# A change to a kernel

A Trainium2 kernel in raw Bass. Each change is traced through the code before it is run; then its result is given, and at the end why.

## The inputs

From the reference program:

~~~python
D_MODEL = 1024
BATCH = 1
SEQ = 256
DEPTH = 2
N_A = DEPTH // 2
N_B = DEPTH - N_A
Q_BLOCK = 128
RMS_EPS = 1e-6
FOX_HEADS = 16
FOX_HEAD_DIM = D_MODEL // FOX_HEADS
FOX_WIDTH = FOX_HEADS * FOX_HEAD_DIM
MLA_HEADS = 16
MLA_NOPE = 64
MLA_ROPE = 32
MLA_V = 64
KV_RANK = 4 * MLA_V
Q_RANK = 12 * MLA_V
ROPE_THETA = 10000.0
D_FF = ((8 * D_MODEL // 3 + 255) // 256) * 256
DEPTH_2 = 1
CHUNK = 64
N_MEM = 256
EPS = 1e-6
SB_HEADS = 8
SB_HEAD_DIM = 64
SB_WIDTH = SB_HEADS * SB_HEAD_DIM
SB_Q_BLOCK = 128
GDN_HEADS = 4
GDN_HEAD_DIM = 128
GDN_WIDTH = GDN_HEADS * GDN_HEAD_DIM
CONV_WIDTH = 4
X_HEADS = 4
X_HEAD_DIM = D_MODEL // X_HEADS
PEER_HEADS = 8
PEER_KEYS = 128
PEER_EXPERTS = PEER_KEYS * PEER_KEYS
PEER_TOPK = 16
PEER_QDIM = 256
PEER_TOKEN_BLOCK = 128
IN_SPLIT_SIZES = (SB_WIDTH, SB_WIDTH, SB_WIDTH, GDN_WIDTH, GDN_WIDTH, GDN_WIDTH, GDN_WIDTH,
                  GDN_HEADS, GDN_HEADS, D_MODEL, D_MODEL)
_drawn_inputs = setup_inputs
def setup_inputs(seed=0):
    out = dict(first_inputs(seed))
    for name, value in second_inputs(seed + 1).items():
        if name != "x":
            out[name + "_2"] = value
    return out
def setup_inputs(seed=0):
    import zlib
    import numpy as np
    out = dict(_drawn_inputs(seed))
    spreads = {}
    factors = {'kv_norm': 4.293,
     'ckv_norm': 3.917,
     'cq_norm': 5.163,
     'gdn_norm_g_2': 4.373,
     'g_cross_2': 6.994,
     'g_mem_2': 6.084,
     'g_final_2': 8.03,
     'g_peer_2': 8.0}
    for name, (base, spread) in spreads.items():
        noise = np.random.default_rng([zlib.crc32(name.encode()), seed]).standard_normal(out[name].shape)
        drawn = base * np.exp(spread * noise) if base else spread * noise
        out[name] = __import__('jax').numpy.asarray(drawn.astype(out[name].dtype))
    for name, factor in factors.items():
        out[name] = (out[name] * factor).astype(out[name].dtype)
    return out
~~~

## The kernel

This version passes the check below. Parts that the changes do not touch are left out, as marked.

~~~python
from contextlib import ExitStack, contextmanager
import numpy as np
import concourse.bass as bass
from concourse import mybir
F32, F32R, U32, I32 = mybir.dt.float32, mybir.dt.float32r, mybir.dt.uint32, mybir.dt.int32
ALU, ACT = mybir.AluOpType, mybir.ActivationFunctionType
AX = mybir.AxisListType.X
ds = bass.ds
P = 128
NT = 2
S = NT * P
D = 1024
# ... lines 13 to 21 left out
TOPK, PH = 16, 8
PICKS = TOPK * PH
RING = 16
# ... lines 25 to 70 left out
class Tally:
# ... lines 72 to 74 left out
    def add(self, sem, n=1):
# ... lines 76 to 79 left out
    def due(self, sem):
        fixed = self.base.get(sem, 0) + self.local.get(sem, 0)
        per = self.per.get(sem.name, 0) if self.i is not None else 0
        return self.i * per + fixed if per else fixed
    def next(self, sem, n=1):
        self.add(sem, n)
        return self.due(sem)
# ... lines 87 to 98 left out
def program(nc, a, out, per_iter):
    with ExitStack() as ctx:
        def sb(name, shape, dt=F32):
            return ctx.enter_context(nc.sbuf_tensor(name, shape, dt))
        sems = {}
        def sem(name):
            if name not in sems:
                sems[name] = ctx.enter_context(nc.semaphore(name))
            return sems[name]
# ... lines 108 to 115 left out
        ps = ctx.enter_context(nc.psum_tensor("ps", [P, 8, 512], F32))
        CT = sb("CT", [P, NCONST])
        SLOT, SLOTR = zip(*(twin(f"SLOT{s}", [P, 4096]) for s in range(4)))
        H = sb("H", [P, NT, D])
        XS = sb("XS", [P, NT, D])
        XT, XTR = twin("XT", [P, KC, S])
        XT2, XT2R = twin("XT2", [P, KC, S])
        V = sb("V", [P, NT, D])
        OT, OTR = twin("OT", [P, KC, S])
        ROWG = sb("ROWG", [P, D])
        GCOL = sb("GCOL", [P, P])
        WF, WFR = twin("WF", [P, KC, 16])
        SS = sb("SS", [P, 16])
        RS = sb("RS", [P, 16])
        BF = sb("BF", [P, 16])
        SM = sb("SM", [P, 64])
        def const(name, rows=P):
            o, w = _COLS[name]
            return CT[0:rows, o:o + w]
        IDENT = const("ident")
# ... lines 136 to 168 left out
        CQHL = (halves(13408, 6, S), halves(7424, 6, S))
# ... lines 170 to 200 left out
        PALL, PTALL = (arena(0, D), arena(6624, D)), (arena(2048, KC, P), arena(5600, KC, P))
# ... lines 202 to 214 left out
        BV, PAF, PBF = arena(3008, NT, 16), arena(3104, NT, 16), arena(3136, NT, 16)
        OH = arena(3300, NT, 256)
# ... lines 217 to 222 stand in the diff
        HELD = [AR[:, 4150:4150 + KC * P], CT[:, 2304:2304 + KC * P]]
        PAIR = [SLOT[j // 2][:, (j % 2) * 2 * D:(j % 2 + 1) * 2 * D] for j in range(4)]
        PAIR += [AR[:, 7960 + 2 * D * j:7960 + 2 * D * (j + 1)] for j in range(5)]
        PAIR += [XS[:].rearrange("p a b -> p (a b)"), CT[:, 256:256 + 2 * D]]
        LATE = len(PAIR)
# ... lines 228 to 233 stand in the diff
        GZ, GL, GG = (view(SMALL[:, 16 + 8 * n_:24 + 8 * n_], NT, 4) for n_ in range(3))
        RAW, EX = SMALL[:, 40:72], SMALL[:, 72:104]
# ... lines 236 to 241 stand in the diff
        used = [sem(f"slot_used{s}") for s in range(4)]
        raw_here = [sem(f"raw_here{s}") for s in range(4)]
        split = [sem("pair_split"), sem("pair_split"), sem("split2"), sem("split3")]
        weight_high = sem("weight_high")
        ring_used = [sem(f"ring_used{j}") for j in range(RING)]
        gathered = [sem(f"gathered{j}") for j in range(RING)]
# ... lines 248 to 252 left out
        def outer(x, n):
            return x.rearrange("p (o m) -> p o m", o=1).to_broadcast([x.shape[0], n, x.shape[1]])
# ... lines 255 to 261 stand in the diff
            return view(x[:], KC, 512)[:, 4 * q:4 * q + 4, :]
        def u_row(j):
            return PAIR[j][:, 0:D]
        def square(t, c):
            return XT[:, 4 * t + 2 * c:4 * t + 2 * c + 2, :].rearrange("p a b -> p (a b)")
        def v_row(j):
            return PAIR[j][:, D:2 * D]
# ... lines 269 to 283 left out
        def _(sp):
            T = Tally(sp, "sp", per_iter)
            def fill(s, *pairs, arrival=here):
                sp.wait_ge(used[s], T.due(used[s]))
# ... lines 288 to 292 left out
            def row_gain(src):
                sp.wait_ge(sem("rowg_used"), T.due(sem("rowg_used")))
                sp.dma_start(ROWG[:], src.to_broadcast([P, D])).then_inc(sem("rowg_here"), 16)
# ... lines 296 to 336 left out
            sp.dma_start(IDENT, a["consts"][:, 0:P]).then_inc(sem("ident_here"), 16)
            for t in range(NT):
                sp.dma_start(H[:, t, :], x_in[:, t, :]).then_inc(sem(f"x_here{t}"), 16)
# ... lines 340 to 342 left out
            for q in range(4):
                ks = slice(2 * q, 2 * q + 2)
# ... lines 345 to 350 left out
            def pair(i):
                w = slot(i % 2, 2, KC, P)
# ... lines 353 to 359 stand in the diff
            wo = a["fox_w_o"][0]
            for i in range(2, PAIRS):
# ... lines 362 to 364 left out
                if i < 6:
                    s, ks = 2 + (i - 2) // 2, slice(i % 2 * 4, i % 2 * 4 + 4)
                    if i % 2 == 0:
                        sp.wait_ge(used[s], T.due(used[s]))
# ... lines 369 to 388 left out
            sp.wait_ge(sem("kept"), T.due(sem("kept")))
# ... lines 390 to 399 left out
            sp.wait_ge(sem("kept"), T.due(sem("kept")))
# ... lines 401 to 406 left out
            sp.wait_ge(sem("kept"), T.due(sem("kept")))
# ... lines 408 to 410 left out
            sp.wait_ge(used[0], T.due(used[0]))
# ... lines 412 to 434 left out
            sp.wait_ge(used[1], T.due(used[1]))
# ... lines 436 to 444 left out
            sp.dma_start(y[:, 0, :], H[:, 0, :]).then_inc(sem("out_done"), 16)
            sp.wait_ge(sem("result"), 2)
            sp.dma_start(y[:, 1, 0:512], H[:, 1, 0:512]).then_inc(sem("out_done"), 16)
            sp.wait_ge(sem("last_result"), 1)
            sp.dma_start(y[:, 1, 512:], H[:, 1, 512:]).then_inc(sem("out_done"), 16)
            sp.wait_ge(sem("out_done"), 16 * 3)
        @block.tensor
        def _(pe):
            T = Tally(pe, "pe", per_iter)
            pending = []
            def first(ins):
                if pending:
                    ins.then_inc(pending.pop(0), 1)
            def take(*banks):
                for b in banks:
                    pe.wait_ge(free["v"][b], T.due(free["v"][b]))
                    pe.wait_ge(free["a"][b], T.due(free["a"][b]))
# ... lines 462 to 468 left out
            def group(outp, pairs):
                pairs = list(pairs)
# ... lines 471 to 676 left out
            def logits_back():
                evacuated(4)
                take(5)
                for t in range(NT):
                    m = pe.transpose(ps[:, 5, 16 * t:16 * t + 16], CUMT[:, t * P:(t + 1) * P], IDENT[0:16, 0:16])
# ... lines 682 to 688 stand in the diff
                m = group(ps[:, 4, 16:32], [(const("upto"), LF[:, 1, :]), (const("ones"), LF[:, 0, :])])
                m.then_inc(full["v"][4], 1)
# ... lines 691 to 784 left out
            for t in range(NT):
# ... lines 786 to 791 left out
                if t == 0:
                    evacuated(4)
                    take(5)
                    pe.matmul(ps[:, 5, 0:S], const("rot"), KRT, start=True, stop=True).then_inc(full["v"][5], 1)
# ... lines 796 to 808 left out
            def mla_proj(grown=False, s=0):
# ... lines 810 to 817 left out
                for hh in range(2):
                    pairs = [thirds(lambda h: w[h][:, k, P * hh:P * hh + P], lambda h: CQHL[h][:, k, :]) for k in range(6)]
                    m = grown_group(ps[:, 0, hh * S:(hh + 1) * S], pairs) if grown else group(ps[:, 0, hh * S:(hh + 1) * S], sum(pairs, []))
# ... lines 821 to 823 left out
            def mla_scores(i):
                evacuated(0, 6)
                for hh in range(2):
                    take(1 + hh)
                    first(pe.matmul(ps[:, 1 + hh, 0:P], QT[:, hh, 0:P], KT[:, hh, 0:P], start=True, stop=True))
# ... lines 829 to 835 stand in the diff
            mla_proj(s=3)
            attend(0, turn_before=False)
            assert not pending
            with T.loop("mla", PAIRS // 2 - 1) as i:
                for n_, s in enumerate((0, 3)):
# ... lines 841 to 843 left out
                    assert not pending
# ... lines 845 to 867 left out
            for t in range(NT):
                take(6 + t)
                grown_group(ps[:, 6 + t, :], [[(cols(XT, t, k), slot(2, KC, 512)[:, k, :])] for k in range(KC)]).then_inc(full["v"][6 + t], 1)
# ... lines 871 to 880 left out
            def sb_sums():
                for hh in range(2):
# ... lines 883 to 888 left out
                    group(o_[:, S:3 * P], [(const("from_"), k_[:, S:3 * P])]).then_inc(full["v"][3 + hh], 1)
# ... lines 890 to 981 left out
            for n_ in range(4):
# ... lines 983 to 986 left out
                pe.matmul(ps[:, b, :], const("ones"), SQ[:, 2 * n_:2 * n_ + 2, :], start=True, stop=True).then_inc(full["v"][b], 1)
# ... lines 988 to 1202 left out
            def tile_query(t, banks):
# ... lines 1204 to 1207 left out
                for q in range(2):
                    take(4 + q)
                    group(ps[:, 4 + q, 0:P], ((PW[:, q, k, :], XT[:, k, own]) for k in range(KC))).then_inc(full["a"][4 + q], 1)
# ... lines 1211 to 1242 left out
            def query(q, held=False):
# ... lines 1244 to 1249 left out
                group(ps[:, 4 + q, 0:S], ((w[:, k, :], XT[:, k, :]) for k in range(KC))).then_inc(full["a"][4 + q], 1)
# ... lines 1251 to 1265 left out
            def mix_v(t, places, closing=False):
                for j in places:
                    pe.wait_ge(sem("diag_ready"), T.next(sem("diag_ready")))
                    for c in range(2):
                        b = 2 * t + c
                        m = pe.matmul(ps[:, b, :], DIAG[:, j, :], v_row(j)[:, c * 512:(c + 1) * 512], start=False, stop=closing)
                        if c == 0:
                            first(m)
                        if closing:
                            m.then_inc(full["v"][b], 1)
                            T.add(free["v"][b])
                    if not closing:
# ... lines 1278 to 1284 stand in the diff
                    mix_v(0, FOURS[0])
                query(0, held=first_head)
                if not first_head:
                    mix_v(0, FOURS[0])
                query(1, held=first_head)
                mix_v(0, FOURS[1])
                match(held=first_head)
                for places in FOURS[2:]:
                    mix_v(0, places)
                for places in FOURS:
                    mix_v(1, places)
                assert not pending
            head(True)
            with T.loop("peer", PH - 2) as i:
                head()
            for places in FOURS:
                mix_v(0, places)
# ... lines 1302 to 1309 stand in the diff
            chain = sem("act_chain")
            spare = []
            def signal(name):
                spare.append(len(spare) % 64)
                act.copy(ASCR[:, spare[-1]:spare[-1] + 1], CT[:, 0:1]).then_inc(sem(name) if isinstance(name, str) else name, 1)
            def root(n=NT):
                act.wait_ge(sem("rms_ready"), T.next(sem("rms_ready")))
                act.activation(RS[:, 0:n], RS[:, 0:n], ACT.Sqrt).then_inc(sem("rstd_ready"), 1)
# ... lines 1318 to 1343 left out
            def high_dn(b):
                act.wait_ge(raw_here[2 + b], T.next(raw_here[2 + b], 16))
                act.wait_ge(sem(f"dn_used{b}"), T.due(sem(f"dn_used{b}")))
# ... lines 1347 to 1367 left out
            def ffn(l):
# ... lines 1369 to 1391 left out
                for t in range(NT):
                    for c in range(2):
                        act.wait_ge(sem("grown"), T.next(sem("grown")))
                        m = act.activation(XS[:, t, c * 512:(c + 1) * 512], H[:, t, c * 512:(c + 1) * 512], ACT.Square,
                                           accum_out=SS[:, 10 + NT * c + t:11 + NT * c + t])
                m.then_inc(sem("squared"), 1)
# ... lines 1398 to 1402 left out
            act.activation(XS[:, 1, :], H[:, 1, :], ACT.Square, accum_out=SS[:, 1:2]).then_inc(sem("squared"), 1)
            root()
            act.wait_ge(sem("ident_here"), T.next(sem("ident_here"), 16))
            for credit in (free["a"][3], free["a"][5], free["a"][2], *ring_used):
# ... lines 1407 to 1413 stand in the diff
            def fox_copy(h):
                act.wait_ge(full["a"][0], T.next(full["a"][0]))
                act.copy(QT[64:80, 0, :], IDENT[64:80, ds(h + 64, 1)].to_broadcast([16, S]))
                act.copy(QT[0:16, 1, :], IDENT[0:16, ds(h + 1, 1)].to_broadcast([16, S]))
# ... lines 1418 to 1427 left out
            for i in range(PAIRS):
# ... lines 1429 to 1431 left out
                if i == PAIRS - 1:
                    act.wait_ge(sem("rms_ready"), T.next(sem("rms_ready")))
                    act.activation(RS[:, 14:16], RS[:, 14:16], ACT.Sqrt).then_inc(sem("memory_scalar"), 1)
# ... lines 1435 to 1437 left out
                if i in (4, 5):
# ... lines 1439 to 1441 left out
                    m = act.activation(XS[:, t, :], MEM[:, t, :], ACT.Square, accum_out=SS[:, 14 + t:15 + t])
                    if t == 1:
                        m.then_inc(sem("squared"), 1)
# ... lines 1445 to 1448 left out
            for g in range(4):
                act.wait_ge(sem("norm_low"), T.next(sem("norm_low")))
# ... lines 1451 to 1457 stand in the diff
            act.copy(KRT, ps[:, 4, 0:S]).then_inc(free["a"][4], 1)
            for t in range(NT):
                act.wait_ge(full["a"][t], T.next(full["a"][t]))
# ... lines 1461 to 1467 stand in the diff
                    act.wait_ge(full["a"][b], T.next(full["a"][b]))
                    act.copy(KVA[:, t, 384 * c:384 * c + 384], ps[:, b, 0:384]).then_inc(free["a"][b], 1)
            signal("kva_ready")
# ... lines 1471 to 1550 left out
            for t in range(NT):
                act.wait_ge(full["a"][6 + t], T.next(full["a"][6 + t]))
                act.activation(V[:, t, 512:], ps[:, 6 + t, :], ACT.Silu).then_inc(free["a"][6 + t], 1)
# ... lines 1554 to 1598 left out
            act.wait_ge(raw_here[1], T.due(raw_here[1]) + 16)
# ... lines 1600 to 1622 left out
            def last_weights():
                act.wait_ge(sem("sums_turned"), T.next(sem("sums_turned")))
                for h in range(D // XD):
                    half = PALL[1][:, h * S:(h + 1) * S]
# ... lines 1627 to 1643 left out
            def root_of(t):
                act.wait_ge(sem("rms_ready"), T.next(sem("rms_ready")))
                act.activation(RS[:, t:t + 1], RS[:, t:t + 1], ACT.Sqrt).then_inc(sem("rstd_ready"), 1)
# ... lines 1647 to 1649 left out
            def gate_exp(t):
                act.wait_ge(sem("best_ready"), T.next(sem("best_ready")))
                act.activation(GX[:, t, :], BV[:, t, :], ACT.Exp, bias=NB[:, t:t + 1], accum_out=GS[:, t:t + 1]).then_inc(sem("gate_exp"), 1)
# ... lines 1653 to 1656 left out
            def diagonals(t, places):
                act.wait_ge(sem("av_ready"), T.next(sem("av_ready")))
                for j in places:
                    act.activation(DIAG[:, j, :], IDENT, ACT.Copy, scale=AV[:, t, j:j + 1]).then_inc(sem("diag_ready"), 1)
# ... lines 1661 to 1680 left out
            def head(first_head=False):
                query_copy(0)
                if first_head:
                    weigh(0, between=lambda: query_copy(1), groups=FOURS[1:])
# ... lines 1685 to 1690 left out
            with T.loop("peer", PH - 2) as i:
                head()
            weigh(0)
# ... lines 1694 to 1701 stand in the diff
            act.wait_ge(sem("gained_half"), 1)
            act.wait_ge(sem("last_root"), 1)
            act.activation(H[:, 1, 0:512], V[:, 0, 0:512], ACT.Copy, scale=RS[:, 1:2]).then_inc(sem("result"), 1)
        @block.gpsimd
        def _(pool):
# ... lines 1707 to 1745 left out
            pool.tensor_copy(MEM_PARTS[0][:], XT[:]).then_inc(sem("pool_high"), 1)
# ... lines 1747 to 1754 left out
            pairs = a["peer_uv"]
            def gather(t, first=False):
                for j in range(RING):
                    if j == 0 or first and j == TOPK // 2:
                        pool.wait_ge(sem("expert_ready"), T.next(sem("expert_ready")))
                    if j == LATE and first:
# ... lines 1761 to 1769 stand in the diff
            chain = sem("dve_chain")
            TT, TS, STT = dve.tensor_tensor, dve.tensor_scalar, dve.scalar_tensor_tensor
            def settled(*banks):
                for b in banks:
                    dve.wait_ge(free["v"][b], T.due(free["v"][b]))
            def rstd(width, n):
                TS(RS[:, 0:n], SS[:, 0:n], 1.0 / width, EPS, ALU.mult, ALU.add).then_inc(chain, 1)
                dve.wait_ge(chain, T.next(chain))
                dve.reciprocal(RS[:, 0:n], RS[:, 0:n]).then_inc(sem("rms_ready"), 1)
                dve.wait_ge(sem("rstd_ready"), T.next(sem("rstd_ready")))
            spare = []
            def signal(name):
                spare.append(34 + len(spare) % 24)
                dve.tensor_copy(SM[:, spare[-1]:spare[-1] + 1], SM[:, 33:34]).then_inc(sem(name), 1)
# ... lines 1784 to 1792 left out
            def scale_rows(dst, src, w):
                for c0 in range(0, w, 512):
                    part = slice(c0, min(c0 + 512, w))
# ... lines 1796 to 1817 left out
            def value(c, t, b=None):
                b = 2 * c + t if b is None else b
                dve.wait_ge(full["v"][b], T.next(full["v"][b]))
                dve.tensor_copy(V[:, t, c * 512:(c + 1) * 512], ps[:, b, :]).then_inc(free["v"][b], 1)
# ... lines 1822 to 1826 left out
            def ffn_residual():
                for t in range(NT):
                    for c in range(2):
                        b = 2 * t + c
                        dve.wait_ge(full["v"][b], T.next(full["v"][b]))
                        half = H[:, t, c * 512:(c + 1) * 512]
                        TT(half, half, ps[:, b, :], ALU.add).then_inc(free["v"][b], 1)
# ... lines 1834 to 1836 left out
                dve.wait_ge(sem("squared"), T.next(sem("squared")))
            def residual(banks_of=lambda c, t: 2 * c + t, order=None):
                for c in range(2):
                    for t in range(NT):
                        b = banks_of(c, t)
                        dve.wait_ge(full["v"][b], T.next(full["v"][b]))
                        half = H[:, t, c * 512:(c + 1) * 512]
                        TT(half, half, ps[:, b, :], ALU.add).then_inc(free["v"][b], 1)
# ... lines 1845 to 1919 left out
            for t in range(NT):
                dve.wait_ge(sem(f"x_here{t}"), T.next(sem(f"x_here{t}"), 16))
                if t == 0:
                    STT(XS[:, t, :], H[:, t, :], 1.0, H[:, t, :], ALU.mult, ALU.mult, accum_out=SS[:, t:t + 1]).then_inc(chain, 1)
                    dve.wait_ge(chain, T.next(chain))
            dve.wait_ge(sem("squared"), T.next(sem("squared")))
            TS(RS[:, 0:NT], SS[:, 0:NT], 1.0 / D, EPS, ALU.mult, ALU.add).then_inc(chain, 1)
            dve.wait_ge(chain, T.next(chain))
            dve.reciprocal(RS[:, 0:NT], RS[:, 0:NT]).then_inc(sem("rms_ready"), 1)
            dve.wait_ge(sem("rstd_ready"), T.next(sem("rstd_ready")))
            scale_rows(XS, H, D)
            dve.wait_ge(full["v"][7], T.next(full["v"][7]))
# ... lines 1932 to 1938 stand in the diff
                    dve.wait_ge(weight_high, T.next(weight_high))
# ... lines 1940 to 1959 left out
            absolute(LF2[:], LF[:]).then_inc(sem("absz_ready"), 1)
# ... lines 1961 to 1967 stand in the diff
            low_pair(1)
# ... lines 1969 to 1971 left out
            T.add(free["v"][4])
            dve.wait_ge(full["v"][5], T.next(full["v"][5]))
# ... lines 1974 to 1980 stand in the diff
                    dve.wait_ge(full["v"][1 + hh], T.next(full["v"][1 + hh]))
                    STT(LG[:, hh, 0:P], ps[:, 1 + hh, 0:P], CQ[:, 0, ds(i * 2 + hh, 1)], CAUSAL[:, P:2 * P], ALU.add, ALU.add)
                    STT(LG[:, hh, P:3 * P], ps[:, 1 + hh, P:3 * P], CQ[:, 1, ds(i * 2 + hh, 1)], CAUSAL, ALU.add, ALU.add).then_inc(free["v"][1 + hh], 1)
# ... lines 1984 to 1990 left out
            for i in range(PAIRS):
# ... lines 1992 to 1995 left out
                if i == PAIRS - 2:
                    dve.wait_ge(sem("squared"), T.next(sem("squared")))
                    TS(RS[:, 14:16], SS[:, 14:16], 1.0 / D, EPS, ALU.mult, ALU.add).then_inc(chain, 1)
                    dve.wait_ge(chain, T.next(chain))
                    dve.reciprocal(RS[:, 14:16], RS[:, 14:16]).then_inc(sem("rms_ready"), 1)
# ... lines 2001 to 2012 left out
            TS(ang, posf, const("inv_freq"), None, ALU.mult).then_inc(chain, 1)
            dve.wait_ge(chain, T.next(chain))
            MAGIC = 12582912.0
            for n_, quarter in ((0, 0.25), (1, 0.0)):
# ... lines 2017 to 2023 left out
                STT(x, k, -PI_PARTS[0], ang, ALU.mult, ALU.add).then_inc(chain, 1)
                dve.wait_ge(chain, T.next(chain))
                STT(x, k, -PI_PARTS[1], x, ALU.mult, ALU.add).then_inc(chain, 1)
                dve.wait_ge(chain, T.next(chain))
                STT(x, k, -PI_PARTS[2], x, ALU.mult, ALU.add).then_inc(chain, 1)
                dve.wait_ge(chain, T.next(chain))
                TS(x, x, quarter * TWO_PI, 3.1415925, ALU.add, ALU.min).then_inc(chain, 1)
# ... lines 2031 to 2037 stand in the diff
            dve.tensor_copy(TABQ[64:96, 0, :], COS[64:96])
            dve.tensor_copy(TABQ[0:32, 1, :], COS[0:32])
            TS(TABQ[96:P, 0, :], SIN[96:P], const("sign")[96:P], None, ALU.mult)
            TS(TABQ[32:64, 1, :], SIN[32:64], const("sign")[32:64], None, ALU.mult).then_inc(chain, 1)
# ... lines 2042 to 2050 left out
            T.add(free["v"][5])
            settled(5)
# ... lines 2053 to 2061 stand in the diff
                dve.wait_ge(sem("high_ready"), T.next(sem("high_ready")))
                low(view(SLOTR[s][:, 0:6 * 2 * P], 6, 2 * P), view(SLOT[s][:, 0:6 * 2 * P], 6, 2 * P), Q_HIGH[s]).then_inc(split[s], 1)
            low_queries(0)
            values(lambda c, t: 4 + 2 * c + t)
            for g in range(3):
                dve.wait_ge(sem("norm_high"), T.next(sem("norm_high")))
                for k in (2 * g, 2 * g + 1):
                    m = STT(CQHL[1][:, k, :], ps[:, g, k % 2 * S:k % 2 * S + S], gcol("cq", k, 1), CQHL[0][:, k, :].bitcast(F32), ALU.mult, ALU.subtract)
# ... lines 2070 to 2076 left out
            def mla_scores():
                for hh in range(2):
                    dve.wait_ge(full["v"][1 + hh], T.next(full["v"][1 + hh]))
                    STT(LG[:, hh, 0:P], ps[:, 1 + hh, 0:P], MLA_SCALE, CAUSAL[:, P:2 * P], ALU.mult, ALU.add)
                    STT(LG[:, hh, P:3 * P], ps[:, 1 + hh, P:3 * P], MLA_SCALE, CAUSAL, ALU.mult, ALU.add).then_inc(free["v"][1 + hh], 1)
# ... lines 2082 to 2102 left out
            gained_rows(H).then_inc(chain, 1)
# ... lines 2104 to 2106 left out
            for t in range(NT):
                dve.wait_ge(full["v"][6 + t], T.next(full["v"][6 + t]))
                dve.tensor_copy(V[:, t, 0:512], ps[:, 6 + t, :]).then_inc(free["v"][6 + t], 1)
# ... lines 2110 to 2117 left out
            def sb_keep():
                for hh in range(2):
# ... lines 2120 to 2123 left out
                    TT(PT[:, hh, 0:384], PT[:, hh, 0:384], const("sb_keep"), ALU.mult).then_inc(sem("keep_ready"), 1)
# ... lines 2125 to 2169 left out
            STT(GG, GZ, -1.0, outer(AEXP, NT), ALU.mult, ALU.mult).then_inc(chain, 1)
# ... lines 2171 to 2188 left out
            for t in range(NT):
                dve.wait_ge(full["v"][2 + t], T.next(full["v"][2 + t]))
                TT(view(DEC[:, t, :], GH, P), outer(const("dmask"), GH), view(ps[:, 2 + t, :], GH, P), ALU.subtract).then_inc(sem("dec_ready"), 1)
# ... lines 2192 to 2220 left out
            for t in range(NT):
# ... lines 2222 to 2225 left out
                TT(view(UI[:, t, :], GH, P), outer(IDENT, GH), view(UI[:, t, :], GH, P), ALU.subtract).then_inc(chain, 1)
                dve.wait_ge(chain, T.next(chain))
            for lev in range(1, 6):
# ... lines 2229 to 2235 left out
                if lev == 3:
                    dve.wait_ge(sem("decays_ready"), T.next(sem("decays_ready")))
                    STT(G[:, 0:4, :], G[:, 0:4, :], float(P) ** -0.5, SQ[:, 4:8, :], ALU.mult, ALU.mult).then_inc(chain, 1)
# ... lines 2239 to 2262 left out
            for c in range(4):
# ... lines 2264 to 2283 left out
                half = slice(c // 2 * 512, c // 2 * 512 + 512)
                TT(MG[:, c % 2, half], ps[:, c, :], GT[0][:, c % 2, half], ALU.mult).then_inc(free["v"][c], 1)
# ... lines 2286 to 2289 left out
            dve.tensor_reduce(SS[:, 0:8], VN[:].rearrange("p t (h d) -> p (t h) d", h=GH), AX, ALU.add).then_inc(chain, 1)
# ... lines 2291 to 2296 left out
            TT(OI[:], OI[:], V[:, :, 512:], ALU.mult).then_inc(chain, 1)
# ... lines 2298 to 2304 left out
            def gated_up(t, c):
                b = 4 + 2 * t + c
                half = XS[:, t, c * 512:(c + 1) * 512]
                dve.wait_ge(full["v"][b], T.next(full["v"][b]))
                TT(half, ps[:, b, :], half, ALU.mult).then_inc(free["v"][b], 1)
# ... lines 2310 to 2320 left out
            def mixed(t):
                for c in range(2):
                    b = 2 + c
                    dve.wait_ge(full["v"][b], T.next(full["v"][b]))
                    half = H[:, t, c * 512:(c + 1) * 512]
                    TT(half, half, ps[:, b, :], ALU.add).then_inc(free["v"][b], 1)
# ... lines 2327 to 2345 left out
            def mem_values(c, t):
                b = 6 - 2 * c + t
                dve.wait_ge(full["v"][b], T.next(full["v"][b]))
                dve.tensor_copy(V[:, t, c * 512:(c + 1) * 512], ps[:, b, :]).then_inc(free["v"][b], 1)
# ... lines 2350 to 2383 left out
            def grown(t, c, b):
                dve.wait_ge(full["v"][b], T.next(full["v"][b]))
                half = H[:, t, c * 512:(c + 1) * 512]
                TT(half, half, ps[:, b, :], ALU.add).then_inc(free["v"][b], 1)
# ... lines 2388 to 2390 left out
            def tile_norm(t, banks):
                own = slice(t, t + 1)
                TT(SS[:, own], SS[:, 10 + t:11 + t], SS[:, 12 + t:13 + t], ALU.add).then_inc(chain, 1)
                dve.wait_ge(chain, T.next(chain))
                TS(RS[:, own], SS[:, own], 1.0 / D, EPS, ALU.mult, ALU.add).then_inc(chain, 1)
                dve.wait_ge(chain, T.next(chain))
                dve.reciprocal(RS[:, own], RS[:, own]).then_inc(sem("rms_ready"), 1)
                dve.wait_ge(sem("rstd_ready"), T.next(sem("rstd_ready")))
                for c in range(2):
                    half = slice(c * 512, c * 512 + 512)
                    TS((XS, V)[t][:, t, half], H[:, t, half], RS[:, own], None, ALU.mult).then_inc(sem("xs_ready"), 1)
                for g, b in enumerate(banks):
                    dve.wait_ge(full["v"][b], T.next(full["v"][b]))
                    TT(XT[:, 4 * g:4 * g + 4, t * P:(t + 1) * P], view(ps[:, b, :], 4, P), inner(gcol("peer", 4 * g, 4), P), ALU.mult).then_inc(free["v"][b], 1)
                    T.add(free["v"][b])
            def tile_rows(t):
                STT(V[:, t, :], H[:, t, :], RS[:, t:t + 1], ROWG[:], ALU.mult, ALU.mult).then_inc(chain, 1)
# ... lines 2408 to 2414 left out
            grown(0, 1, 5).then_inc(chain, 1)
# ... lines 2416 to 2425 left out
            def route(t, ready=False, by_halves=False):
# ... lines 2427 to 2457 left out
                def experts(k0, k1, last=True):
# ... lines 2459 to 2480 left out
                    dve.tensor_reduce(PBF[:, t, own], view(OH[:, 1, 0:16 * n], n, 16), AX, ALU.add).then_inc(chain, 1)
                    dve.wait_ge(chain, T.next(chain))
                    STT(PAF[:, t, own], PAF[:, t, own], float(P), PBF[:, t, own], ALU.mult, ALU.add).then_inc(chain, 1)
                    dve.wait_ge(chain, T.next(chain))
                    dve.tensor_copy(IX[:, t, own], PAF[:, t, own]).then_inc(sem("expert_ready"), 1)
# ... lines 2486 to 2498 left out
            def dots(t, places, last=True):
                for j in places:
                    dve.wait_ge(gathered[j], T.next(gathered[j], 16))
# ... lines 2502 to 2518 left out
            def unit(t, between=None, groups=FOURS, opened=False):
                if not opened:
                    opening(t, groups[0])
                for g, places in enumerate(groups[1:], 1):
# ... lines 2523 to 2526 left out
            def grown_half(t, c):
# ... lines 2528 to 2534 stand in the diff
            def root_from(t, total):
                TS(RS[:, t:t + 1], total, 1.0 / D, EPS, ALU.mult, ALU.add).then_inc(chain, 1)
                dve.wait_ge(chain, T.next(chain))
                dve.reciprocal(RS[:, t:t + 1], RS[:, t:t + 1]).then_inc(sem("rms_ready"), 1)
            def finish_first():
                halves_ = [grown_half(0, c) for c in range(2)]
                for c, half in enumerate(halves_):
                    m = STT(square(0, c), half, 1.0, half, ALU.mult, ALU.mult, accum_out=SS[:, 4 + c:5 + c])
                m.then_inc(chain, 1)
                dve.wait_ge(chain, T.next(chain))
                TT(SS[:, 6:7], SS[:, 4:5], SS[:, 5:6], ALU.add).then_inc(chain, 1)
                dve.wait_ge(chain, T.next(chain))
                root_from(0, SS[:, 6:7])
                dve.wait_ge(sem("rstd_ready"), T.next(sem("rstd_ready")))
# ... lines 2549 to 2567 stand in the diff
            tile_rows(0)
            dots(0, FOURS[0][0:2], last=False)
            grown(1, 1, 7).then_inc(chain, 1)
# ... lines 2571 to 2573 left out
            signal("rowg_used")
            opening(0, FOURS[0], dotted=2)
# ... lines 2576 to 2580 left out
            route(1)
            with T.loop("peer", PH - 2) as i:
# ... lines 2583 to 2588 stand in the diff
PER_ITER = {
    "sp:ffn0": dict(slot_used0=1, slot_used1=1, slot_used2=1, slot_used3=1),
    "sp:mla": dict(slot_used0=1, slot_used1=2, slot_used3=1),
    "sp:ffn1": dict(slot_used0=1, slot_used1=1, slot_used2=1, slot_used3=1),
    "sp:sb": dict(slot_used0=1, slot_used1=1),
# ... lines 2594 to 2631 left out
def kernel(**inputs):
# ... lines 2633 to 2635 left out
    arrays, aps = {}, {}
# ... lines 2637 to 2648 left out
    by_head = np.asarray(inputs["w_pq_2"])[0].reshape(KC, P, PH, 2, P).transpose(2, 1, 3, 0, 4)
    arrays["in_w_pq_by_head"] = np.ascontiguousarray(by_head.reshape(PH, P, 2 * KC * P))
    arrays["in_peer_uv"] = np.concatenate([np.asarray(inputs["peer_u_2"])[0], np.asarray(inputs["peer_v_2"])[0]], 1)
    for name, v in arrays.items():
        aps[name[3:]] = nc.dram_tensor(name, v.shape, mybir.dt.from_np(v.dtype), kind="ExternalInput").ap()
# ... lines 2654 to 2659 stand in the diff
~~~

## The check

Each version is built for the chip and then run in the instruction-level simulator with its race detector on. The run must end, and the outputs must be finite and agree with the reference within bounds. A version can fail by a data race, a semaphore race, a deadlock, NaN or inf, wrong values, a read of memory that it has not written, or a refusal by the build. The simulator fills memory that was never written with NaN and refuses most reads of bytes that still belong to an earlier tile.

## Change 1, to the kernel above

~~~diff
--- before.py
+++ after.py
@@ -217,6 +217,7 @@
         GX, AX_, NB = arena(4000, NT, TOPK), arena(4032, NT, TOPK), arena(4064, NT)
         GS, GR = arena(4068, NT), arena(4072, NT)
         DOT, AV = arena(4080, NT, TOPK), arena(4112, NT, TOPK)
+        CLOSED = [39, 22]
         DIAG = arena(5600, RING, P)
         SUBK = arena(7650, 2, P)
         PW = view(XT2[:].rearrange("p a b -> p (a b)"), 2, KC, P)
@@ -228,6 +229,7 @@
         PAIR += [SLOT[2 + j // 2][:, (j % 2) * 2 * D:(j % 2 + 1) * 2 * D] for j in range(4)] + [OT[:].rearrange("p a b -> p (a b)")]
         TIX, BP, PA, PB = (sb(n_, s_, U32) for n_, s_ in (("TIX", [P, NT, 2, 16]), ("BP", [P, NT, 16]), ("PA", [P, NT, 16]), ("PB", [P, NT, 16])))
         IX = sb("IX", [P, NT, TOPK], U32)
+        IXP = sb("IXP", [P, 2, 4], U32)
         BA, BT, BE = sb("BA", [P, NT, 8]), sb("BT", [P, NT, 4]), sb("BE", [P, NT, 4])
         SMALL = sb("SMALL", [P, 128])
         GSM, AEXP, GDNG = SMALL[:, 0:8], SMALL[:, 8:12], SMALL[:, 12:13]
@@ -236,6 +238,8 @@
         PSCR = sb("PSCR", [P, 16])
         ASCR = sb("ASCR", [P, 64])
         POSI = sb("POSI", [P, S], I32)
+        FOX_GCOL, FOX_LOGF, FOX_CUMT = 1, 2, 3
+        MLA_ANGLE, MLA_KROPE, MLA_KVA = 1, 2, 3
         full = {r: [sem(f"full_{r}{b}") for b in range(8)] for r in "va"}
         free = {r: [sem(f"free_{r}{b}") for b in range(8)] for r in "va"}
         here = [sem(f"slot_here{s}") for s in range(4)]
@@ -255,7 +259,8 @@
         def hd(X, t, h):
             return X[:, t, h * P:(h + 1) * P]
         FOURS = [range(4 * g, 4 * g + 4) for g in range(4)]
-        LAST = FOURS[:3] + [range(12, 14), range(14, 15), range(15, 16)]
+        LAST = FOURS[:3] + [range(12, 14), range(14, 16)]
+        PARTED = range(12, 16)
         def columns(x, g):
             return view(x[:], KC, 512)[:, :, g % 2 * S:g % 2 * S + S]
         def chunks(x, q):
@@ -353,7 +358,7 @@
                 fill(i % 2, (w[:, 0], rows(fw, i * P, i * P + P)), (w[:, 1], rows(fw, D + i * P, D + i * P + P)))
             pair(0)
             pair(1)
-            sp.wait_ge(sem("cumt_ready"), 1)
+            sp.wait_ge(sem("fox_gates"), FOX_CUMT)
             sp.wait_ge(sem("pads_ready"), 1)
             sp.dma_start(KT[64:80, 0, :], CUMT).then_inc(sem("negcum_here"), 16)
             sp.dma_start(KT[0:16, 1, :], CUMT).then_inc(sem("negcum_here"), 16)
@@ -682,7 +687,7 @@
                 m.then_inc(full["v"][5], 1)
                 T.add(free["v"][5])
             def summed():
-                pe.wait_ge(sem("logf_ready"), T.next(sem("logf_ready")))
+                pe.wait_ge(sem("fox_gates"), FOX_LOGF)
                 pe.wait_ge(sem("const_here"), T.next(sem("const_here"), 32))
                 take(4)
                 group(ps[:, 4, 0:16], [(const("upto"), LF[:, 0, :])])
@@ -829,7 +834,7 @@
                     pe.matmul(ps[:, 1 + hh, P:3 * P], QT[:, hh, P:S], KT[:, hh, :], start=True, stop=True).then_inc(full["v"][1 + hh], 1)
                     T.add(free["v"][1 + hh])
             mla_proj(grown=True)
-            pe.wait_ge(sem("krope_ready"), T.next(sem("krope_ready")))
+            pe.wait_ge(sem("mla_keys"), MLA_KROPE)
             evacuated(4, 5, 6, 7)
             mla_scores(0)
             assert not pending
@@ -1278,7 +1283,7 @@
                         m.then_inc(ring_used[j], 1)
             take(0, 1, 2, 3)
             for b in range(4):
-                first(pe.matmul(ps[:, b, :], const("zero"), XT[:, 0:2, :], start=True, stop=False))
+                first(pe.matmul(ps[:, b, :], IDENT, H[:, b // 2, b % 2 * 512:b % 2 * 512 + 512], start=True, stop=False))
             assert not pending
             def head(first_head=False):
                 if first_head:
@@ -1302,8 +1307,10 @@
             for b in range(2):
                 pe.matmul(ps[:, b, 0:1], const("zero"), XT[:, 0, 0:1], start=False, stop=True).then_inc(full["v"][b], 1)
                 T.add(free["v"][b])
-            mix_v(1, range(TOPK - 1))
-            mix_v(1, range(TOPK - 1, TOPK), closing=True)
+            mix_v(1, range(PARTED[0]))
+            for j in PARTED:
+                pe.wait_ge(sem(f"last_v{j}"), 16)
+                mix_v(1, range(j, j + 1), closing=(j == PARTED[-1]))
         @block.scalar
         def _(act):
             T = Tally(act, "act", per_iter)
@@ -1407,7 +1414,7 @@
                 signal(credit)
             act.wait_ge(sem("wf_here"), 16)
             act.copy(WFH, WF[:]).then_inc(sem("norm_high"), 1)
-            act.wait_ge(sem("gcol_ready"), 1)
+            act.wait_ge(sem("fox_gates"), FOX_GCOL)
             high_norm(XHL[0], "attn0")
             act.wait_ge(sem("absz_ready"), T.next(sem("absz_ready")))
             softplus_part(LF2[:]).then_inc(sem("ln_ready"), 1)
@@ -1451,7 +1458,7 @@
                 for k in (2 * g, 2 * g + 1):
                     m = act.activation(XT[:, k, :], ps[:, g, k % 2 * S:k % 2 * S + S], ACT.Copy, scale=gcol("attn1", k, 1))
                 m.then_inc(free["a"][g], 1)
-            act.wait_ge(sem("angle_ready"), T.next(sem("angle_ready")))
+            act.wait_ge(sem("mla_keys"), MLA_ANGLE)
             act.activation(COS, ANG[:, 0, :], ACT.Sin)
             act.activation(SIN, ANG[:, 1, :], ACT.Sin).then_inc(sem("sin_ready"), 1)
             act.wait_ge(full["a"][4], T.next(full["a"][4]))
@@ -1461,7 +1468,7 @@
                 act.copy(KVA[:, t, 0:KVR], ps[:, t, 0:KVR]).then_inc(free["a"][t], 1)
             signal("kva_ready")
             root()
-            act.wait_ge(sem("kva_used"), T.next(sem("kva_used")))
+            act.wait_ge(sem("mla_keys"), MLA_KVA)
             for t in range(NT):
                 for c in range(2):
                     b = (2, 3, 6, 7)[2 * t + c]
@@ -1694,8 +1701,8 @@
             weigh(1, between=lambda: root_of(0), groups=LAST)
             act.activation(ASCR[:, 0:1], CT[:, 0:1], ACT.Sqrt)
             for c, part in ((0, slice(0, 512)), (1, slice(256, 512))):
-                act.wait_ge(sem("grown"), T.next(sem("grown")))
-                m = act.activation(square(1, c)[:, part], H[:, 1, c * 512:(c + 1) * 512][:, part], ACT.Square, accum_out=SS[:, 2 * c:2 * c + 1])
+                act.wait_ge(full["v"][2 + c], CLOSED[c])
+                m = act.activation(square(1, c)[:, part], ps[:, 2 + c, part], ACT.Square, accum_out=SS[:, 2 * c:2 * c + 1])
             m.then_inc(sem("squared"), 1)
             act.wait_ge(sem("rms_ready"), T.next(sem("rms_ready")))
             act.activation(RS[:, 1:2], RS[:, 1:2], ACT.Sqrt).then_inc(sem("last_root"), 1)
@@ -1761,9 +1768,24 @@
                         pool.wait_ge(sem("co_used"), 1)
                     pool.wait_ge(ring_used[j], T.next(ring_used[j]))
                     pool.indirect_dma_start(PAIR[j], None, pairs, bass.IndirectOffsetOnAxis(IX[:, t, j:j + 1], 0)).then_inc(gathered[j], 16)
+            def last_gather(t):
+                pool.wait_ge(sem("expert_ready"), T.next(sem("expert_ready")))
+                for j in range(RING):
+                    pool.wait_ge(ring_used[j], T.next(ring_used[j]))
+                    if j in PARTED:
+                        continue
+                    pool.indirect_dma_start(PAIR[j], None, pairs, bass.IndirectOffsetOnAxis(IX[:, t, j:j + 1], 0)).then_inc(gathered[j], 16)
+                pool.wait_ge(sem("expert_ready"), T.next(sem("expert_ready")))
+                for n_, j in enumerate(PARTED):
+                    pool.indirect_dma_start(u_row(j), None, a["peer_rows"], bass.IndirectOffsetOnAxis(IXP[:, 0, n_:n_ + 1], 0)).then_inc(gathered[j], 16)
+                for n_, j in enumerate(PARTED):
+                    pool.indirect_dma_start(v_row(j), None, a["peer_rows"], bass.IndirectOffsetOnAxis(IXP[:, 1, n_:n_ + 1], 0)).then_inc(sem(f"last_v{j}"), 16)
             for n_ in range(PH):
                 for t in range(NT):
-                    gather(t, first=(n_ == 0 and t == 0))
+                    if (n_, t) == (PH - 1, NT - 1):
+                        last_gather(t)
+                    else:
+                        gather(t, first=(n_ == 0 and t == 0))
         @block.vector
         def _(dve):
             T = Tally(dve, "dve", per_iter)
@@ -1932,7 +1954,7 @@
             dve.tensor_copy(GCOL[:], ps[:, 7, 0:P]).then_inc(free["v"][7], 1)
             T.add(free["v"][7])
             settled(7)
-            signal("gcol_ready")
+            signal("fox_gates")
             def low_quarters(s):
                 for g in range(4):
                     ks = slice(2 * g, 2 * g + 2)
@@ -1961,7 +1983,7 @@
             dve.wait_ge(sem("ln_ready"), T.next(sem("ln_ready")))
             STT(LF[:], LF[:], 0.0, LF2[:], ALU.min, ALU.subtract).then_inc(chain, 1)
             dve.wait_ge(chain, T.next(chain))
-            signal("logf_ready")
+            signal("fox_gates")
             low_pair(0)
             value(0, 0)
             value(0, 1)
@@ -1974,7 +1996,7 @@
             TS(CUMT[:], ps[0:16, 5, 0:S], -1.0, None, ALU.mult).then_inc(free["v"][5], 1)
             T.add(free["v"][5])
             settled(5)
-            signal("cumt_ready")
+            signal("fox_gates")
             value(1, 1)
             def fox_scores(i):
                 for hh in range(2):
@@ -2031,7 +2053,7 @@
                 dve.wait_ge(chain, T.next(chain))
                 TS(x, x, -3.1415925, None, ALU.max).then_inc(chain, 1)
                 dve.wait_ge(chain, T.next(chain))
-            signal("angle_ready")
+            signal("mla_keys")
             dve.wait_ge(sem("sin_ready"), T.next(sem("sin_ready")))
             dve.memset(TABQ[0:64, 0, :], 1.0)
             dve.memset(TABQ[64:P, 1, :], 1.0)
@@ -2053,9 +2075,9 @@
             dve.tensor_copy(KT[64:P, 0, :], KRT[64:P, :])
             dve.tensor_copy(KT[0:64, 1, :], KRT[0:64, :]).then_inc(chain, 1)
             dve.wait_ge(chain, T.next(chain))
-            signal("krope_ready")
+            signal("mla_keys")
             gained(CKT, "ckv", 2)
-            signal("kva_used")
+            signal("mla_keys")
             dve.wait_ge(sem("kva_ready"), T.next(sem("kva_ready")))
             scaled(KVA, KVA, QR)
             def low_queries(s):
@@ -2528,7 +2550,7 @@
                 b = 2 * t + c
                 half = H[:, t, c * 512:(c + 1) * 512]
                 dve.wait_ge(full["v"][b], T.next(full["v"][b]))
-                TT(half, half, ps[:, b, :], ALU.add).then_inc(free["v"][b], 1)
+                dve.tensor_copy(half, ps[:, b, :]).then_inc(free["v"][b], 1)
                 T.add(free["v"][b])
                 settled(b)
                 return half
@@ -2549,19 +2571,21 @@
                 dve.wait_ge(sem("rowg_here"), T.next(sem("rowg_here"), 16))
                 STT(H[:, 0, :], H[:, 0, :], RS[:, 0:1], ROWG[:], ALU.mult, ALU.mult).then_inc(sem("result"), 1)
             def finish_last():
-                half = grown_half(1, 0)
-                signal("grown")
-                TT(V[:, 0, 0:512], half, ROWG[:, 0:512], ALU.mult).then_inc(sem("gained_half"), 1)
-                half = grown_half(1, 1)
-                signal("grown")
-                STT(square(1, 1)[:, 0:256], half[:, 0:256], 1.0, half[:, 0:256], ALU.mult, ALU.mult, accum_out=SS[:, 1:2]).then_inc(chain, 1)
+                dve.wait_ge(full["v"][2], T.next(full["v"][2]))
+                TT(V[:, 0, 0:512], ps[:, 2, :], ROWG[:, 0:512], ALU.mult).then_inc(sem("gained_half"), 1)
+                dve.wait_ge(full["v"][3], T.next(full["v"][3]))
+                assert [T.due(full["v"][b]) for b in (2, 3)] == CLOSED, [T.due(full["v"][b]) for b in (2, 3)]
+                half = ps[:, 3, :]
+                dve.tensor_copy(H[:, 1, 512:768], half[:, 0:256]).then_inc(chain, 1)
+                dve.wait_ge(chain, T.next(chain))
+                STT(square(1, 1)[:, 0:256], H[:, 1, 512:768], 1.0, H[:, 1, 512:768], ALU.mult, ALU.mult, accum_out=SS[:, 1:2]).then_inc(chain, 1)
                 dve.wait_ge(chain, T.next(chain))
                 dve.wait_ge(sem("squared"), T.next(sem("squared")))
                 dve.tensor_reduce(SS[:, 3:4], SS[:, 0:3], AX, ALU.add).then_inc(chain, 1)
                 dve.wait_ge(chain, T.next(chain))
                 root_from(1, SS[:, 3:4])
                 dve.wait_ge(sem("last_root"), 1)
-                STT(half, half, RS[:, 1:2], ROWG[:, 512:], ALU.mult, ALU.mult).then_inc(sem("last_result"), 1)
+                STT(H[:, 1, 512:], half, RS[:, 1:2], ROWG[:, 512:], ALU.mult, ALU.mult).then_inc(sem("last_result"), 1)
             route(0, ready=True, by_halves=True)
             dve.wait_ge(sem("rowg_here"), T.next(sem("rowg_here"), 16))
             grown(1, 0, 6)
@@ -2583,6 +2607,10 @@
                 for t in range(NT):
                     unit(t)
                     route(t)
+            dve.wait_ge(sem("expert_ready"), NT * PH + 1)
+            dve.tensor_single_scalar(IXP[:, 0, :], IX[:, 1, 12:16], 1, ALU.logical_shift_left).then_inc(chain, 1)
+            dve.wait_ge(chain, T.next(chain))
+            dve.tensor_single_scalar(IXP[:, 1, :], IXP[:, 0, :], 1, ALU.bitwise_or).then_inc(sem("expert_ready"), 1)
             unit(0)
             unit(1, between=finish_first, groups=LAST)
             finish_last()
@@ -2654,6 +2682,7 @@
     out = nc.dram_tensor("out_0", (1, S, D), F32, kind="ExternalOutput").ap()
     aps["kept_memory"] = nc.dram_tensor("kept_memory", (2, P, KC, S), F32, kind="Internal").ap()
     aps["kept_keys"] = nc.dram_tensor("kept_keys", (P, KC * S), F32, kind="Internal").ap()
+    aps["peer_rows"] = aps["peer_uv"].rearrange("e (h d) -> (e h) d", h=2)
     program(nc, aps, out, PER_ITER)
     r = run_bass_kernel_spmd(nc, [arrays], core_ids=[0])
     return r.results[0]["out_0"]
~~~

### Trace

1. The hunks, in order.
- `CLOSED = [39, 22]`: constants for `full["v"][2]`, `full["v"][3]`.
- `IXP`: new U32 tile [P, 2, 4].
- Six level constants for two merged semaphores, `fox_gates` and `mla_keys`.
- `LAST` becomes five groups; `PARTED = range(12, 16)`.
- SP, PE and ACT waits move to `fox_gates` (3, 2, 1) and `mla_keys` (2, 1, 3).
- PE: banks 0 to 3 are opened with `IDENT` × `H` instead of zeros.
- PE: the last `mix_v(1, ...)` waits on `last_v12..15`; closing on j = 15.
- ACT: the final squares read `ps[:, 2 + c, part]` after `full["v"][2 + c] >= CLOSED[c]`.
- Pool: `last_gather` splits places 12 to 15 into u and v gathers from `peer_rows`.
- DVE: six `signal` calls renamed.
- DVE: `grown_half` copies instead of adding.
- DVE: `finish_last` reads banks 2 and 3 directly.
- DVE: writes `IXP`, one more `expert_ready` increment.
- Host: `peer_rows` is `peer_uv` seen as `(e h) d`.

2. Merged semaphores. Can a wait be met by the wrong increment? All increments come from `signal` on DVE, one per `tensor_copy`. `fox_gates`: after `GCOL` gives 1, after `LF` 2, after `CUMT` 3; ACT waits 1, PE 2, SP 3, which matches. `mla_keys`: angle 1, krope 2, kva 3; ACT waits 1, PE 2, ACT 3. Each signal follows `settled` or a `chain` wait except the sixth, which follows `gained`, as `kva_used` did. Between angle and krope DVE waits `sin_ready`. The Trainium skill, "PSUM — Partial Sum Buffer", states that the VectorE queue is strict FIFO; the values name the same events as before. The semaphore count drops by four and rises by four (`last_v12..15`), net zero.

3. The seed matmul. `pe.matmul(ps[:, b, :], IDENT, H[:, b // 2, b % 2 * 512:...], start=True, stop=False)`: b = 0 reads `H[:, 0, 0:512]`, b = 3 reads `H[:, 1, 512:1024]`; 512 fp32 columns, one bank, both operands F32 in SBUF. Is `H` final by then? Among DVE's writers are `grown(0, 1, 5)`, `grown(1, 0, 6)` and `grown(1, 1, 7)`, the last two after `route(0, ready=True, by_halves=True)`. PE's printed wait is `take(0, 1, 2, 3)`, on `free` of banks 0 to 3. `tile_norm(t, banks)` frees its banks after reading `H[:, t]`, so if tile 1's banks are among 0 to 3 the order holds; the calls with their banks are left out, so this is not decided. `IDENT` is `CT[:, 0:P]`-wide and `PAIR` uses `CT[:, 256:...]`; `diagonals` still reads `IDENT` later, so it is live.

4. `expert_ready`. Increments come from `experts`. The first `route(0, by_halves=True)` matches two waits in `gather(first=True)` (j = 0 and j = 8): value 2. Then tile 0 and tile 1 routes for the other gathers: 16 gathers in all, 17 increments. `NT * PH + 1` = 2·8 + 1 = 17, so DVE's wait means the last `IX[:, 1]` write has completed. The `bitwise_or` raises it to 18. Pool: 15 `gather` calls use 16 waits, `last_gather` waits 17 then 18. The counts agree, and `IXP` is written before its first read.

5. Indices. `IXP[:, 0] = IX << 1`, `IXP[:, 1] = that | 1`, with a `chain` wait between. Expert 16383 gives rows 32766 and 32767; `peer_rows` has 32768 rows of D. Row 2e is u, row 2e + 1 is v, since `peer_uv` concatenates u then v on axis 1. In bounds and right.

6. Split gathers. `last_gather` waits `ring_used[j]` for all 16 j before `continue`, so `PAIR[12..15]` are free. `u_row(j)` increments `gathered[j]` by 16, which `dots` waits on; `v_row(j)` increments `last_v{j}`, which PE waits at 16 before reading it. Each semaphore has one DMA in flight. Deadlock? Pool's wait for 18 needs DVE to pass 17, its own earlier increment, before `unit(0)`; no cycle. `diag_ready` waits: 12 + 4 = 16, as before 15 + 1. `LAST` is used by both `weigh` and `unit`, so group counts stay paired. Non-closing j = 12 to 14 increment `ring_used`, closing j = 15 does not, unchanged.

7. `grown_half` now serves only `finish_first`, banks 0 and 1. `tensor_copy(half, ps[:, b, :])` after `full["v"][b]`; the seed read of `H[:, 0]` is an earlier matmul than the one carrying that increment, and matmuls complete in program order. The copy holds H plus the mix, equal to the old add.

8. `CLOSED`. The assert compares `T.due(full["v"][2])`, `T.due(full["v"][3])` with 39 and 22 at build time. The earlier uses of these semaphores are mostly left out, so the totals cannot be formed. If they hold, ACT's waits are met by the closing matmuls of j = 15: c = 0 increments bank 2, c = 1 bank 3.

9. Bank 2 after closing. PE increments `full["v"][2]` to 39. ACT: `act.wait_ge(full["v"][2], 39)`, then Square reading `ps[:, 2, 0:512]`. DVE: `dve.wait_ge(full["v"][2], T.next(...))`, also 39, then `TT(V[:, 0, 0:512], ps[:, 2, :], ROWG[:, 0:512], ALU.mult)`. Does anything order the two reads? ACT's preceding instructions are `weigh(1, ...)` and a Sqrt on `ASCR`; its last dependence on DVE is `av_ready`, which precedes PE's closing matmul. DVE's TT waits for nothing from ACT after the closing; `squared` is waited only later, before `tensor_reduce`. ACT's `gained_half` wait comes after its squares. Both engines are released by one increment and read the same bank over all 128 partitions. The Trainium skill, "PSUM — Partial Sum Buffer", states that two engines on one bank and quadrant at once collide, read against read included, raising an error with wrong data. In the old code ACT read `H` in SBUF after `grown`. The conflict is new and unordered.

10. Bank 3. ACT reads `ps[:, 3, 256:512]` after 22; DVE copies `ps[:, 3, 0:256]` after the same 22. Disjoint columns of one bank still collide by that same statement. A second unordered pair. The final `STT(H[:, 1, 512:], half, ...)` follows `squared` and `last_root`, so it is ordered after ACT's reads; one PSUM tensor input each, legal.

11. Sums. `SS[:, 0]` from bank 2, `SS[:, 2]` from bank 3's upper half, `SS[:, 1]` from DVE's copied lower half; reduced over 0:3. `H[:, 1, 0:512]` is written by ACT from `V` after `gained_half` and `last_root`. The arithmetic is right.

12. Weighing. The build is expected to go through, provided the assert of step 8 holds. The seed read of step 3 is undecided, and would also be an unordered access if open. The ScalarE and VectorE reads of bank 2 in step 9, then bank 3, lack any ordering on every schedule. The forecast is a data race through a PSUM bank conflict; a pass would need the check to let read-against-read on a bank go.

Verdict before the run: it fails with a data race (chance of passing: 22 in 100).

### Result

The version failed with a data race.

~~~text
PsumBankConflict: PSUM bank conflict (core 0): Activation READ(ps) and the earlier DVE READ(ps) both use PSUM bank 2, partitions 0-31, and nothing orders them: the earlier instruction is DVE instruction #2037 and engine Activation is only synchronized with DVE instructions through #2036.
Prior Instruction I-10055 : DVE TensorTensor wait:S[full_v2]>=39 out=[dt.float32@V_set:[[2048, 128], [1, 512]]] in=[dt.float32@ps_set+1024:[[4096, 128], [1, 512]], dt.float32@ROWG_set:[[1024, 128], [1, 512]]] op=AluOpType.mult  update:S[gained_half]++1
Current Instruction I-6719 : ACT Activation wait:S[full_v2]>=39 out=[dt.float32@XT_set+1024:[[2048, 128], [1, 512]], dt.float32@SS_set:[[16, 128], [1, 1]]] in=[dt.float32@ps_set+1024:[[4096, 128], [1, 512]], 0, 1, 0] func=ActivationFunctionType.Square 
~~~

## Trying a fix

Steps 9 and 10 found this. DVE #2037, the TensorTensor raising gained_half, and the Activation Square both wait only for full_v2 >= 39 on bank 2; bank 3 repeats it. ACT must wait for each DVE read, keeping the direct PSUM reads: gained_half supplies both levels.

~~~diff
--- before.py
+++ after.py
@@ -1703,4 +1703,5 @@
             for c, part in ((0, slice(0, 512)), (1, slice(256, 512))):
                 act.wait_ge(full["v"][2 + c], CLOSED[c])
+                act.wait_ge(sem("gained_half"), c + 1)
                 m = act.activation(square(1, c)[:, part], ps[:, 2 + c, part], ACT.Square, accum_out=SS[:, 2 * c:2 * c + 1])
             m.then_inc(sem("squared"), 1)
@@ -2577,6 +2578,6 @@
                 assert [T.due(full["v"][b]) for b in (2, 3)] == CLOSED, [T.due(full["v"][b]) for b in (2, 3)]
                 half = ps[:, 3, :]
-                dve.tensor_copy(H[:, 1, 512:768], half[:, 0:256]).then_inc(chain, 1)
-                dve.wait_ge(chain, T.next(chain))
+                dve.tensor_copy(H[:, 1, 512:768], half[:, 0:256]).then_inc(sem("gained_half"), 1)
+                dve.wait_ge(sem("gained_half"), 2)
                 STT(square(1, 1)[:, 0:256], H[:, 1, 512:768], 1.0, H[:, 1, 512:768], ALU.mult, ALU.mult, accum_out=SS[:, 1:2]).then_inc(chain, 1)
                 dve.wait_ge(chain, T.next(chain))
~~~

The product raises gained_half to 1 and the copy to 2, so each Square follows the DVE read of its bank. DVE returns to bank 3 only after squared and last_root. Neither DVE increment waits for ACT, so no cycle forms. The second increment follows the first on DVE, so ACT's wait for 1 should not race. The chain increment and its T.next leave together. A fault hidden until the end, or wrong values, remains the main risk. Chance of passing: 86 in 100.

The patched version passed the check.

The run confirms that the two reads of bank 2 are now ordered and that both `gained_half` levels are met; it was not made on a chip. The patch cures the fault, giving up the overlap of DVE's read and ACT's Square on each bank. "ACT must wait for each DVE read" is too strict: DVE waiting for ACT's Squares would order them too. The bank 3 hunk was not tested alone.

## Why change 1 failed

The rule is in the Trainium skill, "PSUM — Partial Sum Buffer": two engines on one bank and quadrant at once collide, read against read included. Before the change ACT read `H` in SBUF after `grown`, and of the two engines only DVE read banks 2 and 3 at this point.

A chip would be harmed too: the same page states that overlapping reads raise an error and mostly return wrong data.

The trace in hindsight. Step 9 decided it. The failing build went through, so the assert of step 8 held for 39 and 22; step 8 rested on left-out lines. Step 3 also rested on left-out lines; the patched version keeps the seed matmul and drew no report, which removes that doubt for the check. Step 4's 17 assumed the left-out calls of `experts`; the patched version keeps those lines and passes. Step 10's second pair, on bank 3, is not named by the message and was not run on its own; the patched version orders it as well.

To carry over. When a change moves a ScalarE or VectorE read from SBUF into PSUM, list every engine that touches that bank and quadrant after the matmul's increment. Two engines released by the same semaphore value may use them at once, and this is a conflict even between readers of disjoint columns, unless one waits, directly or through another engine, on the other's completion.
